# A change to a kernel

A Trainium2 kernel in raw Bass. Each change is traced through the code before it is run; then its result is given, and at the end why.

## The inputs

From the reference program:

~~~python
D_MODEL = 1024
BATCH = 1
SEQ = 1024
DEPTH = 2
CHUNK = 64
N_MIXERS = 2
EPS = 1e-6
RET_HEADS = 4
RET_QK_DIM = D_MODEL // RET_HEADS
RET_V_DIM = 2 * D_MODEL // RET_HEADS
RET_QK_WIDTH = RET_HEADS * RET_QK_DIM
RET_WIDTH = RET_HEADS * RET_V_DIM
ROPE_BASE = 10000.0
ATT_HEADS = 16
ATT_HEAD_DIM = 2 * D_MODEL // ATT_HEADS
ATT_WIDTH = ATT_HEADS * ATT_HEAD_DIM
LEFT_CHUNKS = 8
BAND = (LEFT_CHUNKS + 1) * CHUNK
MAX_REL = 2 * CHUNK
N_RET_LAYERS = (DEPTH + 1) // 2
N_ATT_LAYERS = DEPTH // 2
DEPTH_2 = 1
POOL_WINDOWS = (2, 4, 8, 16)
POOL_WIDTH = D_MODEL // 2
POOL_GROUP = POOL_WIDTH // len(POOL_WINDOWS)
N_HEADS = 8
QK_NOPE = 64
QK_ROPE = 32
QK_HEAD = QK_NOPE + QK_ROPE
V_HEAD = 64
ATTN_WIDTH = N_HEADS * V_HEAD
Q_LORA = D_MODEL // 4
KV_LORA = D_MODEL // 8
MIX_WIDTH = POOL_WIDTH + ATTN_WIDTH
IN_SPLITS = (POOL_WIDTH, POOL_WIDTH, Q_LORA, KV_LORA, QK_ROPE, ATTN_WIDTH)
IN_WIDTH = sum(IN_SPLITS)
ROPE_THETA = 10000.0
Q_BLOCK = 128
def setup_inputs(seed=0):
    out = dict(first_inputs(seed))
    for name, value in second_inputs(seed + 1).items():
        if name != "x":
            out[name + "_2"] = value
    return out
def setup_inputs(seed=0):
    import zlib
    import numpy as np
    out = dict(_drawn_inputs(seed))
    spreads = {}
    factors = {'att_q_g': 8.0,
     'att_k_g': 8.0,
     'att_rel_bias': 2.772,
     'ada_b_2': 6.256,
     'norm_g_2': 6.959,
     'pool_scale_2': 8.0,
     'g_q_lat_2': 8.0,
     'w_uq_2': 5.587,
     'g_kv_lat_2': 8.0,
     'g_qnorm_2': 8.0,
     'g_knorm_2': 8.0}
    for name, (base, spread) in spreads.items():
        noise = np.random.default_rng([zlib.crc32(name.encode()), seed]).standard_normal(out[name].shape)
        drawn = base * np.exp(spread * noise) if base else spread * noise
        out[name] = __import__('jax').numpy.asarray(drawn.astype(out[name].dtype))
    for name, factor in factors.items():
        out[name] = (out[name] * factor).astype(out[name].dtype)
    return out
~~~

## The kernel

This version passes the check below. Parts that the changes do not touch are left out, as marked.

~~~python
from contextlib import ExitStack
import math
import numpy as np
import concourse.bass as bass
from concourse import mybir
F32 = mybir.dt.float32
F32R = mybir.dt.float32r
I32 = mybir.dt.int32
ALU = mybir.AluOpType
ACT = mybir.ActivationFunctionType
AX = mybir.AxisListType
P = 128
D = 1024
# ... lines 14 to 26 left out
LEFT = 4
# ... lines 28 to 30 left out
LH, LQK, LNOPE, LROPE, LV = 8, 96, 64, 32, 64
# ... lines 32 to 36 left out
TWO_PI = 2.0 * math.pi
C1 = 6.28125
C2 = round((TWO_PI - C1) * 2**20) / 2**20
# ... lines 40 to 46 stand in the diff
for _h in range(4):
    BLOCKS[RQK[_h]] = (32 * _h + 8, "F", None, 256)
    BLOCKS[RV[_h]] = (32 * _h, "T", None, 256)
    BLOCKS[RG[_h]] = (32 * _h + 16, "F", "silu", 256)
    BLOCKS[AV[_h]] = (ATT0 + 40 * _h, "T", None, 256)
    BLOCKS[AQ[_h]] = (ATT0 + 40 * _h + 8, "T", "unit", 256)
    BLOCKS[AK[_h]] = (ATT0 + 40 * _h + 16, "T", "unit", 256)
# ... lines 54 to 58 left out
SILU = [s for s in range(32) if BLOCKS[s][2] == "silu"]
UNIT = [s for s in range(32) if BLOCKS[s][2] == "unit"]
QUADS = ("c11", "c21", "c22", "c12")
# ... lines 62 to 78 stand in the diff
        for c in range(4):
            out[l, c] = len(slots)
            slots += [("O", l, c, k) for k in range(PAIRS[l] // 2)]
    return slots, product, out, up
WSLOTS, PRODUCT, OUT, UP = _ring()
VARIANTS = ("a11", "a12", "a22", "s2", "s3", "s1", "s4")
V_AT = {"a11": 0, "a12": 16, "s3": 32, "s4": 48, "s2": 64, "s1": 80, "a22": 96}
# ... lines 86 to 91 stand in the diff
ADA_BLOCKS = (*range(1, 10), *range(13, 18))
O_EARLY = (4, 5, 4)
L_FIRST = 4
LAST = 2
def raw_load(j, s):
    l = 2 if s >= 28 else 1 if s >= 12 else 0
    return 1 + s + 8 * l
# ... lines 99 to 104 left out
def build_program(nc, t):
    with ExitStack() as ctx:
        def sb(name, shape, dt=F32):
            return ctx.enter_context(nc.sbuf_tensor(name, shape, dt))
# ... lines 109 to 116 left out
        eps = sb("eps", [P, 1])
        ccol = sb("ccol", [P, 5, KD])
        st = sb("st", [P, 192])
        gains = sb("gains", [P, 16])
        qk_rows = sb("qk_rows", [P, 2, LROPE])
        cos2 = sb("cos2", [P, NT, HR])
        sin2 = sb("sin2", [P, NT, HR])
        cols = sb("cols", [P, 3, 2, KD])
        norm_col = sb("norm_col", [P, 3, KD])
# ... lines 126 to 132 stand in the diff
        def place(name, at, shape, dt=F32):
            size = 4 * int(np.prod(shape[1:]))
            assert at * 1024 + size <= ARENA * 1024, (name, at, size)
            with ExitStack() as own:
                if at:
                    own.enter_context(nc.sbuf_tensor(f"below_{name}", [P, int(at * 256)], F32))
                return own.enter_context(nc.sbuf_tensor(name, shape, dt))
        x_hi = {v: place(f"{v}_hi", V_AT[v], [P, 4, 512], F32R) for v in VARIANTS}
        x_lo = {v: place(f"{v}_lo", V_AT[v] + 8, [P, 4, 512], F32R) for v in VARIANTS}
        x_raw = {v: place(f"{v}_raw", at, [P, 4, 512]) for v, at in (
# ... lines 143 to 148 stand in the diff
        raw_second = [place(f"raw_second{i}", at, [P, 1024]) for i, at in enumerate((124, 120))]
        m1_second = [place(f"m1_second{l}", at, [P, 1024]) for l, at in enumerate((186, 186, 196))]
        x_in = place("x_in", 164, [P, 4, D])
        xn = place("xn", 180, [P, 4, D])
        x_first = place("x_first", 64, [P, 4, D])
        ada_first = [place(f"ada_first{n}", at, [P, ADA, 512]) for n, at in enumerate((0, 18, 36, 80))]
        acc_first = place("acc_first", 100, [P, 4, 512])
        ang = place("ang", 186, [P, S])
        turns = place("turns", 190, [P, S])
# ... lines 158 to 164 stand in the diff
        sin = place("sin", 200, [P, S])
        r_q = [place(f"r_q{n}", at, [P, 2, S]) for n, at in enumerate((164, 96))]
        r_k = [place(f"r_k{n}", at, [P, 2, S]) for n, at in enumerate((172, 104))]
# ... lines 168 to 223 left out
        ld = [sem(f"raw_in{j}") for j in range(5)]
        second_in = [sem(f"second_in{i}") for i in range(2)]
        w_rounded, w_split, w_used = sem("w_rounded"), sem("w_split"), sem("w_used")
        sums_done = sem("sums_done")
        m1s_done = sem("m1s_done")
        ev = sem("ev")
        p_silu, p_unit = sem("p_silu"), sem("p_unit")
        u_sums, u_roots = sem("u_sums"), sem("u_roots")
        chain = sem("chain")
        stored = {c: sem(f"stored_{c}") for c in QUADS}
# ... lines 234 to 241 left out
        m_in, m_acc, m_red, m_row, m_st = (
# ... lines 243 to 267 left out
        (l_sums, l_roots, l_latok, l_diff, l_ydone, l_yready, l_lturned, l_lhi, l_llo, l_rcopied,
         l_updone, l_upfree, l_sq, l_rr, l_kchain, l_sdone, l_max, l_neg, l_exp, l_rinv, l_prob,
         l_vhi, l_vfree, l_phi, l_half_ok, l_hturned, l_headhi, l_hlow, l_pdone, l_pevac, l_odone, l_added, l_gated) = (
            sem(n) for n in ("l_sums", "l_roots", "l_latok", "l_diff", "l_ydone", "l_yready",
                             "l_lturned", "l_lhi", "l_llo", "l_rcopied", "l_updone", "l_upfree", "l_sq", "l_rr",
# ... lines 273 to 279 stand in the diff
            return 2 * l + a
        def turn_place(a, k):
            return (k + 4) % 8 if a else k
        TURNED_ACT, TURNED_DVE = ((0, 2, 4, 6), (4, 5, 6, 7, 0, 2, 3)), ((1, 3, 5, 7), (1,))
        def turned_evac(engine, l, a, k):
            if k in TURNED_ACT[a]:
                engine.wait_ge(n_act, 11 * l + 4 * a + TURNED_ACT[a].index(k) + 1)
            else:
                engine.wait_ge(n_dve, 5 * l + 4 * a + TURNED_DVE[a].index(k) + 1)
# ... lines 289 to 301 left out
        def set_of(s, i):
            if s in FIRST_BLOCK[0:3]:
                return (0, 0, 2, 3, 0, 3, 2)[i]
            if s - 1 in FIRST_BLOCK[0:3]:
# ... lines 306 to 314 stand in the diff
            nw = BLOCKS[s][3]
            return banks.rearrange("p b (h n) -> p b h n", h=2)[:, :, :, 0:nw]
# ... lines 317 to 334 stand in the diff
                if i < 2 and s - 1 in FIRST_BLOCK[0:3]:
                    return second_quad(s, i)[:, 2 * j:2 * j + 2]
                return raw_quad(SOURCE[i], s)[:, 2 * j:2 * j + 2]
            if kind[0] == "U":
                if kind[1] < 2:
                    return up_part(raw[R11][:, :], kind[1])
                j, e = (R11, R12, R22)[kind[1] // 2], kind[1] % 2
            else:
                _, l, c, k = kind
# ... lines 344 to 348 left out
        def w_ring(ring, n):
            kind = WSLOTS[n]
# ... lines 351 to 358 left out
            if kind[0] == "P":
                nw = BLOCKS[kind[1]][3]
# ... lines 361 to 414 left out
        QUERY_BANK = (2, 6, 0, 2, 6, 0, 2, 6)
        VALUE_BANK = (4, 5, 7, 4, 5, 7, 6, 7)
# ... lines 417 to 445 left out
        def _(sp):
            def load_raw(j, s):
                k0, nw = (4 if j in (R21, R22) else 0), BLOCKS[s][3]
                c0 = nw if j in (R12, R22) else 0
                w0 = BLOCKS[s][0] + k0
                sp.dma_start(raw_quad(j, s), t["w"][w0:w0 + 4, :, c0:c0 + nw].rearrange("k p n -> p k n"))\
                    .then_inc(ld[j], 16)
            def load_second(l, i):
# ... lines 454 to 456 left out
                nw, w0 = BLOCKS[s][3], BLOCKS[s][0] + 4 * i
                sp.dma_start(second_quad(s, i), t["w"][w0:w0 + 4, :, 0:nw].rearrange("k p n -> p k n"))\
                    .then_inc(second_in[i], 16)
            def load_pair(l, p):
                j, _ = raw_pair(l, p)
                w0 = out_rows(l, p)
                sp.dma_start((raw_mix if l == 2 else raw)[j][:, :].rearrange("p (k n) -> p k n", k=2),
                             t["w"][w0:w0 + 2].rearrange("k p n -> p k n")).then_inc(ld[j], 16)
            def load_up(p):
                j, w0 = (R11, R12, R22)[p], MIX0 + 32 + (4, 0, 2)[p]
                sp.dma_start(raw[j][:, :].rearrange("p (k n) -> p k n", k=2),
                             t["w"][w0:w0 + 2].rearrange("k p n -> p k n")).then_inc(ld[j], 16)
            def next_pair(l, p):
                sp.wait_ge(w_split, OUT[l, 0] + 2 * (p - 4) + 2)
                load_pair(l, p)
            def store(s, quad):
                n = SILU.index(s) if s in SILU else UNIT.index(s) if s in UNIT else None
                kind = BLOCKS[s][2]
# ... lines 475 to 497 stand in the diff
                sp.wait_ge(n_turned, 16 if n < 9 else 32)
                sp.dma_start(ada_c[:, :, :], t["ada"][4 + n]).then_inc(m_in, 16)
            def ada_store(n):
                sp.wait_ge(m_row, n + 1)
                sp.dma_start(t["mod"][4 + n:5 + n], m_rowbuf[0:1, :]).then_inc(m_st, 16)
            def x_load(l, a, b):
                src = t["x"] if l == 0 else t["res"]
                m = 4 * a + b
                sp.dma_start(x_in[:, b], src[m * P:(m + 1) * P, :]).then_inc(x_got[b], 16)
            def x_save(l, a, b):
                m = 4 * a + b
# ... lines 509 to 518 stand in the diff
                        elif l < 2:
                            load_pair(l, p)
                        elif p < 3:
# ... lines 522 to 550 stand in the diff
                        after(5)
                    store(s, "c22")
                    store(s, "c12")
                if after:
                    after(6)
            def gate_load(l):
                sp.wait_ge(m_st, 16 * (6 * l + 2))
                sp.dma_start(gate[:, :], t["mod"][6 * l + 4:6 * l + 6, :].rearrange("a n -> (a n)")
                             .partition_broadcast(P)).then_inc(gate_in, 16)
            def col_load(l):
                sp.wait_ge(m_st, 16 * (6 * l + 2))
# ... lines 562 to 866 left out
        def _(pe):
            def product(out, a_hi_, a_lo_, b_hi_, b_lo_, first, last):
                pe.matmul(out, a_hi_, b_hi_, start=first, stop=False, skip_group_check=True)
                pe.matmul(out, a_hi_, b_lo_, start=False, stop=False, skip_group_check=True)
                return pe.matmul(out, a_lo_, b_hi_, start=False, stop=last, skip_group_check=True)
# ... lines 872 to 883 left out
            def bank_wait(s, i):
                if s in FIRST_BLOCK[0:3]:
                    if i < 4 and s > 0:
                        pe.wait_ge(ev, evicted(s - 1, "c12"))
                    if i == 0 and s > 0:
                        pe.wait_ge(o_free, 16 * FIRST_BLOCK.index(s) - 4)
                    if i == 1:
                        pe.wait_ge(m1s_done, s + 1)
                    if i > 3:
                        pe.wait_ge(ev, evicted(s, ("c11", "u2", "c21")[i - 4]))
                    return
                if s - 1 in FIRST_BLOCK[0:3]:
                    if i == 1:
                        pe.wait_ge(m1s_done, s + 1)
                    elif i in (3, 4, 5):
                        pe.wait_ge(ev, evicted(s - 1, {3: "v", 4: "u3", 5: "c12"}[i]))
                    elif i in (2, 6):
                        pe.wait_ge(ev, evicted(s, {2: "c11", 6: "u2"}[i]))
                    return
                if s - 2 in FIRST_BLOCK[0:3] and i < 4:
                    pe.wait_ge(ev, evicted(s - 1, ("u3", "c21", "v", "c12")[i]))
# ... lines 905 to 911 stand in the diff
                if i == 4:
# ... lines 913 to 919 stand in the diff
                added = i == 1 and s - 1 in FIRST_BLOCK[0:3]
                bank_wait(s, i)
                for j in range(2):
                    n = PRODUCT[s, i] + j
                    pe.wait_ge(w_split, n + 1)
                    if s == FIRST_BLOCK[l]:
                        pe.wait_ge(x_split, split_count(l, v, j))
                    hi, lo = w_ring(w_hi, n), w_ring(w_lo, n)
                    for e in range(2):
# ... lines 929 to 933 left out
                        if (s, i, k) == (11, 6, 2):
                            pe.wait_ge(ev, evicted(11, "c21"))
# ... lines 936 to 939 left out
                        for b in range(2 if kind == "F" else 4):
                            cut = slice(b * P, (b + 1) * P)
                            if kind == "F":
                                mm = product(out[:, b], hi[:, e, cut], lo[:, e, cut], x_hi[v][:, k], x_lo[v][:, k],
                                             k == 0 and not added, k == 3)
                            else:
                                mm = product(out[:, b // 2, b % 2], x_hi[v][:, k, cut], x_lo[v][:, k, cut],
# ... lines 947 to 1165 left out
            if LAST > 1:
# ... lines 1167 to 1296 left out
                def l_first_outputs(b):
                    for k in range(L_FIRST):
                        pe.wait_ge(w_split, OUT[2, 0] + k + 1)
                        pe.wait_ge(o_split, o_split_count(2, 0, k // 2))
                        mm = product(ps[:, b], o_tiles(o_hi[2], 2, 0, k, b), o_tiles(o_lo[2], 2, 0, k, b),
# ... lines 1302 to 1340 left out
        def _(act):
            act_links = [0]
            def act_link(ins):
                act_links[0] += 1
                ins.then_inc(act_chain, 1)
# ... lines 1346 to 1352 stand in the diff
                            act.wait_ge(second_in[i], 16 * (FIRST_BLOCK.index(s - 1) + 1))
                    elif j == 0 and i in (0, 1, 6):
                        act.wait_ge(ld[SOURCE[i]], 16 * raw_load(SOURCE[i], s))
                    elif j == 0:
                        act.wait_ge(sums_done, 4 * s + {2: 4, 3: 3, 4: 2, 5: 1}[i])
                elif kind[0] == "U":
                    if kind[1] % 2 == 0:
                        act.wait_ge(ld[(R11, R12, R22)[kind[1] // 2]], 16 * 49)
                else:
                    _, l, q, k = kind
                    slot = q * (PAIRS[l] // 2) + k
                    if slot % 2 == 0:
                        j, count = raw_pair(l, slot // 2)
                        act.wait_ge(ld[j], 16 * count)
                if kind[0] == "U" and kind[1] in (2, 3):
                    act.wait_ge(w_split, product_end(31, 2))
                elif kind[0] == "U":
                    act.wait_ge(w_used, n - RING + 1 - (2 if kind[1] > 3 else 0))
                elif n >= RING:
                    act.wait_ge(w_used, n - RING + 1)
                act.activation(w_ring(w_hi, n), w_source(n), ACT.Copy).then_inc(w_rounded, 1)
            def stats(l, a, b):
                e = 8 * l + 4 * a + b
                src = x_first if l == 0 and a else x_in
# ... lines 1377 to 1384 left out
                act.activation(n_st[:, 1, l, 4 * a + b:4 * a + b + 1], n_st[:, 0, l, 4 * a + b:4 * a + b + 1], ACT.Sqrt,
                               scale=1.0 / D, bias=eps[:, 0:1]).then_inc(n_root, 1)
            def turned(l, a, k):
                act.wait_ge(cols_ready, l + 1)
                act.wait_ge(n_turned, 8 * half_of(l, a) + turn_place(a, k) + 1)
                dst = x_raw[("a11", "a12", "a21", "a22")[2 * a + k // 4]]
                act.activation(dst[:, k % 4], ps[:, 4 + k % 4], ACT.Identity, scale=cols[:, l, 1, k:k + 1],
                               bias=cols[:, l, 0, k:k + 1]).then_inc(n_act, 1)
# ... lines 1393 to 1405 left out
            def o_round_pair(l, a, kp):
                if l == 0:
# ... lines 1408 to 1412 left out
                    for c in range(2):
                        at = 2 * kp + c
                        ins = act.activation(o_hi[0][a][:, at // 4, at % 4], o_raw[0][a][:, at // 4, at % 4], ACT.Identity,
                                             scale=gn_col[:, at:at + 1])
                    ins.then_inc(o_round, 1)
# ... lines 1418 to 1426 left out
                        act.wait_ge(l_gated, 2 * (4 * kp - 5) + a + 1)
                act.activation(o_pair(o_hi[l], l, a, kp), o_pair(o_raw[l], l, a, kp), ACT.Copy).then_inc(o_round, 1)
# ... lines 1429 to 1448 stand in the diff
                    for b in range(3):
                        stats(l, 1, b)
                hi(PRODUCT[s + 1, 0])
                if l:
                    stats(l, 1, 3)
                hi(PRODUCT[s + 1, 0] + 1)
# ... lines 1455 to 1475 left out
                product_slots(s + 1, SECOND_ORDER[2])
            def projections(l, meanwhile=None):
# ... lines 1478 to 1484 stand in the diff
                            elif i > 1:
                                product_slots(s, SECOND_ORDER[i + 1])
                        elif s + 1 < end:
                            product_slots(s + 1, 0)
                        elif l == 2:
# ... lines 1490 to 1498 stand in the diff
                        if i == 6:
                            post(s, "c21")
                        if meanwhile:
                            meanwhile(s, i)
                        if i == 6 and s in ADA_BLOCKS:
                            n = ADA_BLOCKS.index(s)
                            act.wait_ge(m_red, n + 1)
                            if n:
                                act.wait_ge(m_st, 16 * n)
# ... lines 1508 to 1789 left out
        def _(dve):
            links = [0]
            def link(ins):
                links[0] += 1
                ins.then_inc(chain, 1)
                dve.wait_ge(chain, links[0])
            def normalized(l, a, b):
                e = 8 * l + 4 * a + b
                r = n_st[:, 1, l, 4 * a + b:4 * a + b + 1]
                src = x_first if l == 0 and a else x_in
                dve.wait_ge(n_root, e + 1)
                link(dve.reciprocal(r, r))
                dst = x_first if l == 0 and a else xn
                dve.tensor_scalar(dst[:, b], src[:, b], r, None, ALU.mult).then_inc(n_xn, 1)
            def turned(l, a, k):
                dve.wait_ge(n_turned, 8 * half_of(l, a) + turn_place(a, k) + 1)
                dst = x_raw[("a11", "a12", "a21", "a22")[2 * a + k // 4]]
# ... lines 1807 to 1813 left out
            def operand_sum(l, v, c):
                left, op, right = {"s1": ("a21", ALU.add, "a22"), "s2": ("s1", ALU.subtract, "a11"),
# ... lines 1816 to 1823 left out
            def weight_sum(s, n):
                dst, left, right = WEIGHT_SUMS[n]
                dve.wait_ge(sums_done, 4 * s + n)
                if n == 0:
                    dve.wait_ge(ld[R11], 16 * raw_load(R11, s))
                    dve.wait_ge(ld[R12], 16 * raw_load(R12, s))
                    if s:
                        dve.wait_ge(w_split, product_end(s - 1, 5))
                if n == 1:
                    dve.wait_ge(ld[R22], 16 * raw_load(R22, s))
                if n == 2:
                    dve.wait_ge(w_split, product_end(s, 0))
                if n == 3:
                    if s - 1 in FIRST_BLOCK[0:3]:
                        dve.wait_ge(ld[R21], 16 * raw_load(R21, s))
# ... lines 1839 to 1844 stand in the diff
                    "c21": (2, m1s, u3, None), "c22": (5, u3, u3, None), "v": (5, u2, u2, None),
                    "c12": (6, u2, u2, None)}[what]
                dve.wait_ge(w_used, product_end(s, i))
                if what == "u2" and s in FIRST_BLOCK[0:3]:
                    dve.wait_ge(w_split, product_end(s + 1, 1))
                if what == "u2":
                    base = m1_home(s)
                if free:
                    dve.wait_ge(stored[free], 16 * s)
                if what in ("c11", "u2"):
                    dve.wait_ge(m1s_done, s + 1)
                dve.wait_ge(ev, evicted(s, what) - 1)
                if what == "c11" and s - 1 in FIRST_BLOCK[0:3]:
                    dve.tensor_copy(quad_tile(c11, s), product_banks(s, 1)).then_inc(ev, 1)
                    return
# ... lines 1860 to 1876 stand in the diff
                c = ccol[:, 3 if which == 2 else 0]
                if third == 0:
# ... lines 1879 to 1881 left out
                for k in ((0, 1, 2), (3, 4, 5), (6, 7))[third]:
                    other = ada_c[:, KD] if k == 0 else acc[:, :]
                    ins = dve.scalar_tensor_tensor(acc[:, :], ada_c[:, k], c[:, k:k + 1], other, ALU.mult, ALU.add)
                    if k < KD - 1:
                        link(ins)
                    else:
                        ins.then_inc(m_acc, 1)
            def first_block(l):
# ... lines 1890 to 1918 left out
                evict(s, "c22")
                evict(s, "v")
            def projections(l, meanwhile=None):
# ... lines 1922 to 1936 stand in the diff
                    evict(s, "c11")
# ... lines 1938 to 1968 stand in the diff
                n = 16 * l + 4 * q + b
                cut = slice(512 * c, 512 * c + 512)
                if b == 3:
                    dve.wait_ge(w_used, out_end(l, q))
# ... lines 1973 to 1978 left out
                dve.tensor_tensor(o_tmp[:, n % 2], ps[:, 4 * (q % 2) + b], gate[:, cut], ALU.mult).then_inc(o_free, 1)
# ... lines 1980 to 1982 left out
                dve.tensor_tensor(x_in[:, b, cut], x_in[:, b, cut], o_tmp[:, n % 2], ALU.add).then_inc(o_x, 1)
            def o_split_pair(l, a, kp):
                dve.wait_ge(o_round, o_split_count(l, a, kp))
                if l == 0:
                    for c in range(2):
                        at = 2 * kp + c
                        ins = dve.scalar_tensor_tensor(
# ... lines 1990 to 2457 left out
    bias = np.concatenate([ab.reshape(18, 1, 1, 512), np.zeros((18, P - 1, 1, 512), np.float32)], 1)
# ... lines 2459 to 2491 left out
def kernel(**inputs):
# ... lines 2493 to 2499 left out
    t["res"] = nc.dram_tensor("res", (S, D), F32, kind="Internal").ap()
# ... lines 2501 to 2506 left out
~~~

## The check

Each version is built for the chip and then run in the instruction-level simulator with its race detector on. The run must end, and the outputs must be finite and agree with the reference within bounds. A version can fail by a data race, a semaphore race, a deadlock, NaN or inf, wrong values, a read of memory that it has not written, or a refusal by the build. The simulator fills memory that was never written with NaN and refuses most reads of bytes that still belong to an earlier tile.

## Change 1, to the kernel above

~~~diff
--- before.py
+++ after.py
@@ -40,7 +40,7 @@
 C3 = TWO_PI - C1 - C2
 MAGIC = 1.5 * 2**23
 RQK, RV, RG = (0, 2, 4, 5), (1, 3, 6, 7), (8, 9, 10, 11)
-AV, AQ, AK, AG = (12, 17, 26, 27), (18, 20, 22, 24), (19, 21, 23, 25), (13, 14, 15, 16)
+AV, AQ, AK, AG = (12, 17, 18, 27), (19, 21, 23, 25), (20, 22, 24, 26), (13, 14, 15, 16)
 LU, LAT, LGP, LGA = 28, 29, 30, 31
 FIRST_BLOCK = (0, 12, 28, 32)
 BLOCKS = {}
@@ -62,17 +62,26 @@
 RING = 4
 PAIRS = (32, 32, 16)
 SECOND_ORDER = (0, 1, 4, 3, 2, 5, 6)
+WIDE = AQ
+WIDE_ORDER = (0, 3, 1, 4, 5, 2, 6)
+def wide_of(s):
+    return s if s in WIDE else s - 1 if s - 1 in WIDE else None
 def product_order(l):
     first = FIRST_BLOCK[l]
     second = [(first + 1, i) for i in SECOND_ORDER]
     start = [(first, 0), second[0], (first, 1), second[1]] + [(first, i) for i in range(2, 7)] + second[2:]
-    return start + [(s, i) for s in range(first + 2, FIRST_BLOCK[l + 1]) for i in range(7)]
+    rest = [s for s in range(first + 2, FIRST_BLOCK[l + 1]) if s - 1 not in WIDE]
+    return start + [(s, i) for s in rest for i in (WIDE_ORDER if s in WIDE else range(7))]
 def _ring():
     slots, product, out, up = [], {}, {}, []
     for l in range(3):
         for s, i in product_order(l):
             product[s, i] = len(slots)
-            slots += [("P", s, i, j) for j in range(2)]
+            if s in WIDE:
+                product[s + 1, i] = len(slots)
+                slots += [("W", s, i, k) for k in range(4)]
+            else:
+                slots += [("P", s, i, j) for j in range(2)]
         if l == 2:
             up = [len(slots) + n for n in range(6)]
             slots += [("U", n) for n in range(6)]
@@ -86,6 +95,7 @@
 SUM_ORDER = (("s1", 0), ("s2", 0), ("s1", 1), ("s4", 0), ("s2", 1), ("s3", 0), ("s4", 1), ("s3", 1))
 R11, R12, R21, R22, RX = range(5)
 SOURCE = (R11, R21, R21, R11, R12, RX, R22)
+WIDE_SUMS = (0, 2, 1, 3)
 WEIGHT_SUMS = ((RX, R12, R11), (R12, R22, R12), (R11, R22, RX), (R21, R21, R11))
 A_PIECES = ((0, 0), (1, 0), (0, 1), (1, 1))
 ORDER = (0, 4, 1, 5, 2, 6, 3, 7)
@@ -126,7 +136,7 @@
         gn_col = sb("gn_col", [P, 16])
         n_st = sb("n_st", [P, 2, 3, NT])
         r_st = sb("r_st", [P, 2, RH * NT])
-        u_st = sb("u_st", [P, 2, 4, 8])
+        u_st = (sb("u_st", [P, 2, 4, 8]), r_st[:, :, :].rearrange("p a (q m) -> p a q m", q=4))
         ps = ctx.enter_context(nc.psum_tensor("ps", [P, 8, 512], F32))
         psf = ps[:, :, :].rearrange("p b n -> p (b n)")
         ARENA = 204
@@ -143,6 +153,10 @@
             ("a11", 32), ("a12", 56), ("a21", 40), ("a22", 80), ("s1", 88), ("s2", 48), ("s3", 40), ("s4", 56))}
         m1s, c11, u2, u3 = (place(n, 112 + 4 * k, [P, 1024]) for k, n in enumerate(("m1s", "c11", "u2", "u3")))
         quads = {"c11": c11, "c21": m1s, "c22": u3, "c12": u2}
+        m1s_k, c11_k, u2_k, u3_k = (place(n, at, [P, 1024]) for n, at in (
+            ("m1s_k", 176), ("c11_k", 152), ("u2_k", 180), ("u3_k", 156)))
+        quads_k = {"c11": c11_k, "c21": m1s_k, "c22": u3_k, "c12": u2_k}
+        raw_wide = [place(f"raw_wide{j}", at, [P, 4, 512]) for j, at in enumerate((184, 192, 144, 168, 160))]
         w_hi = place("w_hi", 128, [P, RING, 512], F32R)
         w_lo = place("w_lo", 136, [P, RING, 512], F32R)
         raw = [place(f"raw{j}", 144 + 4 * j, [P, 1024]) for j in range(5)]
@@ -158,7 +172,7 @@
         ada_c = place("ada_c", 164, [P, ADA, 512])
         acc = place("acc", 182, [P, 512])
         m_rowbuf = place("m_rowbuf", 184, [P, 512])
-        u_sq = place("u_sq", 196, [P, 1024])
+        u_sq = place("u_sq", 200, [P, 1024])
         gate = place("gate", 196, [P, D])
         o_tmp = place("o_tmp", 200, [P, 2, 512])
         cos = place("cos", 196, [P, S])
@@ -273,7 +287,7 @@
                              "l_kchain", "l_sdone", "l_max", "l_neg", "l_exp", "l_rinv",
                              "l_prob", "l_vhi", "l_vfree", "l_phi", "l_half_ok", "l_hturned", "l_headhi", "l_hlow", "l_pdone", "l_pevac", "l_odone", "l_added", "l_gated"))
         def product_end(s, i):
-            return PRODUCT[s, i] + 2
+            return PRODUCT[s, i] + (2 if wide_of(s) is None else 4)
         def out_end(l, c):
             return OUT[l, c] + PAIRS[l] // 2
         def half_of(l, a):
@@ -306,9 +320,24 @@
                 return (1, 1, 1, 3, 0, 2, 3)[i]
             return (2 * (s % 2) + (0, 1, 2, 3, 0, 1, 0)[i]) % 4
         EV = {"c11": 1, "u2": 2, "u3": 3, "c21": 4, "c22": 5, "v": 6, "c12": 7}
+        EV_WIDE = {"u2": 1, "c11": 3, "u3": 5, "c22": 7, "c21": 9, "c12": 12}
         def evicted(s, what):
-            return 7 * s + EV[what]
+            w = wide_of(s)
+            if w is None:
+                return 7 * s + EV[what]
+            return 7 * w + EV_WIDE[what] + (0 if s == w else 2 if what == "c12" else 1)
+        def unit_count(s, quad):
+            w = wide_of(s)
+            return 8 * WIDE.index(w) + 2 * ("c11", "c22", "c21", "c12").index(quad) + (s - w) + 1
+        def quad_buf(s, quad):
+            return quads_k[quad] if s - 1 in WIDE else quads[quad]
+        def wide_bank(s, i):
+            return 4 * ((WIDE_ORDER.index(i) + WIDE.index(s) + 1) % 2)
         def product_banks(s, i):
+            w = wide_of(s)
+            if w is not None:
+                b = wide_bank(w, i)
+                return ps[:, b:b + 4, 256 * (s - w):256 * (s - w) + 256]
             banks = ps[:, 2 * set_of(s, i):2 * set_of(s, i) + 2, :]
             if BLOCKS[s][1] == "F":
                 return banks
@@ -317,18 +346,25 @@
         def quad_tile(buf, s):
             if BLOCKS[s][1] == "F":
                 return buf[:, :].rearrange("p (b n) -> p b n", b=2)
+            if wide_of(s) is not None:
+                return buf[:, :].rearrange("p (b n) -> p b n", b=4)
             nw = BLOCKS[s][3]
             return buf[:, 0:4 * nw].rearrange("p (b h n) -> p b h n", b=2, h=2)
         def raw_quad(j, s):
+            w = wide_of(s)
+            if w is not None:
+                return raw_wide[j][:, :, 256 * (s - w):256 * (s - w) + 256]
             return raw[j][:, 0:4 * BLOCKS[s][3]].rearrange("p (k n) -> p k n", k=4)
         def second_quad(s, i):
             return raw_second[i][:, 0:4 * BLOCKS[s][3]].rearrange("p (k n) -> p k n", k=4)
         def m1_home(s):
-            return m1_second[FIRST_BLOCK.index(s - 1)] if s - 1 in FIRST_BLOCK[0:3] else m1s
+            return m1_second[FIRST_BLOCK.index(s - 1)] if s - 1 in FIRST_BLOCK[0:3] else quad_buf(s, "c21")
         def ada_bank(s):
             return 2 * set_of(s, 4 if s - 1 in FIRST_BLOCK[0:3] else 3)
         def w_source(n):
             kind = WSLOTS[n]
+            if kind[0] == "W":
+                return raw_wide[SOURCE[kind[2]]][:, kind[3]]
             if kind[0] == "P":
                 _, s, i, j = kind
                 nw = BLOCKS[s][3]
@@ -475,23 +511,23 @@
                 if kind == "silu":
                     sp.wait_ge(p_silu, 4 * n + QUADS.index(quad) + 1)
                 elif kind == "unit":
-                    sp.wait_ge(p_unit, 4 * n + QUADS.index(quad) + 1)
+                    sp.wait_ge(p_unit, unit_count(s, quad))
                 else:
                     sp.wait_ge(ev, evicted(s, quad))
                 a, c = int(quad[1]) - 1, int(quad[2]) - 1
-                buf = quad_tile(quads[quad], s)
+                buf = quad_tile(quad_buf(s, quad), s)
                 if BLOCKS[s][1] == "F":
                     rows, columns = slice(256 * c, 256 * c + 256), slice(512 * a, 512 * a + 512)
                     src = buf
                 else:
                     nw = BLOCKS[s][3]
                     rows, columns = slice(512 * a, 512 * a + 512), slice(nw * c, nw * c + nw)
-                    src = quads[quad][:, 0:4 * nw].rearrange("p (b n) -> p b n", b=4)
+                    src = quad_buf(s, quad)[:, 0:4 * nw].rearrange("p (b n) -> p b n", b=4)
                 sp.dma_start(rows_of(s)[rows, columns].rearrange("(b p) n -> p b n", p=P), src)\
                     .then_inc(stored[quad], 16)
             def in_memory(s):
                 for quad in QUADS:
-                    sp.wait_ge(stored[quad], 16 * (s + 1))
+                    sp.wait_ge(stored[quad], 16 * (s + (2 if s in WIDE else 1)))
             def ada_load(n):
                 if n:
                     sp.wait_ge(m_acc, n)
@@ -509,10 +545,51 @@
                 sp.wait_ge(o_x, 16 * l + 8 * a + 4 + b + 1)
                 sp.dma_start((t["res"] if l < LAST else t["out"])[m * P:(m + 1) * P, :], x_in[:, b])\
                     .then_inc(x_saved[b], 16)
+            def wide_store(s, quad):
+                for e in range(2):
+                    store(s + e, quad)
+            def wide_load(j, s):
+                for e in range(2):
+                    load_raw(j, s + e)
+            def wide_block(s, early):
+                following = s + 2 in WIDE
+                if s - 1 in UNIT:
+                    wide_store(s - 2, "c21")
+                sp.wait_ge(w_split, product_end(s, 3))
+                if following:
+                    wide_load(R11, s + 2)
+                if s - 1 in UNIT:
+                    wide_store(s - 2, "c12")
+                sp.wait_ge(w_split, product_end(s, 4))
+                if following:
+                    wide_load(R12, s + 2)
+                wide_store(s, "c11")
+                sp.wait_ge(w_split, product_end(s, 2))
+                if following:
+                    wide_load(R21, s + 2)
+                else:
+                    load_raw(R11, s + 2)
+                    load_raw(R12, s + 2)
+                    sp.wait_ge(stored["c11"], 16 * (s + 2))
+                    load_raw(R21, s + 2)
+                wide_store(s, "c22")
+                sp.wait_ge(w_split, product_end(s, 6))
+                if following:
+                    wide_load(R22, s + 2)
+                    return
+                early[s + 2]()
+                sp.wait_ge(stored["c22"], 16 * (s + 2))
+                load_raw(R22, s + 2)
+                wide_store(s, "c21")
+                wide_store(s, "c12")
             def projections(l, early=None, after=None):
                 first, end = FIRST_BLOCK[l], FIRST_BLOCK[l + 1]
                 for s in range(first, end):
                     last = s == end - 1
+                    if s in WIDE:
+                        wide_block(s, early)
+                    if wide_of(s) is not None:
+                        continue
                     def reload(j, p):
                         if not last:
                             load_raw(j, s + 1)
@@ -522,29 +599,40 @@
                             load_up(p)
                     if s - 1 in ADA_BLOCKS:
                         ada_store(ADA_BLOCKS.index(s - 1))
-                    if early and s in early:
+                    if early and s in early and s - 1 not in UNIT:
                         early[s]()
+                    if s + 1 in WIDE:
+                        sp.wait_ge(m_st, 16 * 14)
+                        wide_load(R11, s + 1)
+                        wide_load(R12, s + 1)
+                        wide_load(R22, s + 1)
                     if s == 1:
                         late_loads()
                     if last and after:
                         after(0)
                         after(1)
                     sp.wait_ge(w_split, product_end(s, 2))
-                    reload(R21, 3)
+                    if s + 1 not in WIDE:
+                        reload(R21, 3)
                     store(s, "c11")
                     if last and after:
                         after(2)
                     sp.wait_ge(w_split, product_end(s, 3))
-                    reload(R11, 0)
+                    if s + 1 not in WIDE:
+                        reload(R11, 0)
                     if last and after:
                         after(3)
                     sp.wait_ge(w_split, product_end(s, 4))
-                    reload(R12, 1)
+                    if s + 1 in WIDE:
+                        wide_load(R21, s + 1)
+                    else:
+                        reload(R12, 1)
                     if last and after:
                         after(4)
                     store(s, "c21")
                     sp.wait_ge(w_split, product_end(s, 6))
-                    reload(R22, 2)
+                    if s + 1 not in WIDE:
+                        reload(R22, 2)
                     if s + 1 in ADA_BLOCKS:
                         ada_load(ADA_BLOCKS.index(s + 1))
                     if last and after:
@@ -905,7 +993,9 @@
                     if i == 0 and s - 1 in ADA_BLOCKS:
                         pe.wait_ge(m_row, ADA_BLOCKS.index(s - 1) + 1)
                     return
-                if i < 4:
+                if i < 4 and s - 1 in UNIT:
+                    pe.wait_ge(ev, evicted(s - 1, ("c21", "c21", "c12", "c12")[i]))
+                elif i < 4:
                     pe.wait_ge(ev, evicted(s - 1, ("c21", "u2", "c12", "v")[i]))
                 if i == 1 and s - 1 in ADA_BLOCKS:
                     pe.wait_ge(m_row, ADA_BLOCKS.index(s - 1) + 1)
@@ -913,7 +1003,28 @@
                     pe.wait_ge(m1s_done, s + 1)
                 if i > 4:
                     pe.wait_ge(ev, evicted(s, "c11" if i == 5 else "u3"))
+            def wide_product(s, i):
+                v, b0 = VARIANTS[i], wide_bank(s, i)
+                if i == 0:
+                    pe.wait_ge(ev, evicted(s - 1, "c21"))
+                elif i == 3:
+                    pe.wait_ge(ev, evicted(s - 1, "c12"))
+                elif i == 1:
+                    pe.wait_ge(m1s_done, s + 2)
+                else:
+                    pe.wait_ge(ev, evicted(s + 1, {4: "u2", 5: "c11", 2: "u3", 6: "c22"}[i]))
+                for k in range(4):
+                    n = PRODUCT[s, i] + k
+                    pe.wait_ge(w_split, n + 1)
+                    for b in range(4):
+                        cut = slice(b * P, (b + 1) * P)
+                        mm = product(ps[:, b0 + b], x_hi[v][:, k, cut], x_lo[v][:, k, cut], w_hi[:, n % RING],
+                                     w_lo[:, n % RING], k == 0 and i in (0, 3, 5), k == 3)
+                    mm.then_inc(w_used, 1)
             def block_product(l, s, i):
+                if s in WIDE:
+                    wide_product(s, i)
+                    return
                 v = VARIANTS[i]
                 kind, nw = BLOCKS[s][1], BLOCKS[s][3]
                 out = product_banks(s, i)
@@ -1346,7 +1457,13 @@
                 act.wait_ge(act_chain, act_links[0])
             def hi(n):
                 kind = WSLOTS[n]
-                if kind[0] == "P":
+                if kind[0] == "W":
+                    _, s, i, k = kind
+                    if k == 0 and i in (0, 1, 6):
+                        act.wait_ge(ld[SOURCE[i]], 16 * raw_load(SOURCE[i], s + 1))
+                    elif k == 0:
+                        act.wait_ge(sums_done, 4 * s + {2: 8, 3: 4, 4: 6, 5: 2}[i])
+                elif kind[0] == "P":
                     _, s, i, j = kind
                     if i < 2 and s - 1 in FIRST_BLOCK[0:3]:
                         if j == 0:
@@ -1429,20 +1546,35 @@
             def m1s_copy(s):
                 act.wait_ge(w_used, product_end(s, 0))
                 if s - 1 not in FIRST_BLOCK[0:3]:
-                    act.wait_ge(stored["c21"], 16 * s)
+                    act.wait_ge(stored["c21"], 16 * (s if wide_of(s) is None else wide_of(s)))
                 act.activation(quad_tile(m1_home(s), s), product_banks(s, 0), ACT.Copy).then_inc(m1s_done, 1)
             def post(s, quad):
                 if s in SILU:
                     act.wait_ge(ev, evicted(s, quad))
                     act.activation(quads[quad][:, :], quads[quad][:, :], ACT.Silu).then_inc(p_silu, 1)
                 elif s in UNIT:
-                    q = QUADS.index(quad)
-                    act.wait_ge(u_sums, 4 * UNIT.index(s) + q + 1)
-                    act.activation(u_st[:, 1, q], u_st[:, 0, q], ACT.Sqrt, scale=1.0 / P, bias=eps[:, 0:1])\
+                    q, e = QUADS.index(quad), s - wide_of(s)
+                    act.wait_ge(u_sums, unit_count(s, quad))
+                    act.activation(u_st[e][:, 1, q], u_st[e][:, 0, q], ACT.Sqrt, scale=1.0 / P, bias=eps[:, 0:1])\
                         .then_inc(u_roots, 1)
             def product_slots(s, i):
-                for j in range(2):
+                for j in range(2 if wide_of(s) is None else 4):
                     hi(PRODUCT[s, i] + j)
+            def wide_block(s):
+                for p, i in enumerate(WIDE_ORDER):
+                    if p == 1:
+                        for e in range(2):
+                            m1s_copy(s + e)
+                    ahead = PRODUCT[s, i] + RING
+                    hi(ahead)
+                    hi(ahead + 1)
+                    quad = {0: "c12", 3: "c11", 5: "c22", 6: "c21"}.get(p)
+                    if quad and (p or s - 1 in UNIT):
+                        for e in range(2):
+                            post(s + e if p else s + e - 2, quad)
+                    if p < 6 or s + 2 in WIDE:
+                        hi(ahead + 2)
+                        hi(ahead + 3)
             def first_block(l):
                 s = FIRST_BLOCK[l]
                 if l:
@@ -1478,7 +1610,9 @@
                 first_block(l)
                 first, end = FIRST_BLOCK[l] + 1, FIRST_BLOCK[l + 1]
                 for s in range(first, end):
-                    for i in range(7):
+                    if s in WIDE:
+                        wide_block(s)
+                    for i in range(7 if wide_of(s) is None else 0):
                         if i < 6:
                             if s > first:
                                 product_slots(s, i + 1)
@@ -1490,9 +1624,12 @@
                             hi(UP[0])
                         if i == 1 and s > first:
                             m1s_copy(s)
-                        if i == 0 and s > first:
+                        if i == 0 and s > first and s - 1 not in UNIT:
                             post(s - 1, "c22")
-                        if i == 1 and s > first:
+                        if i == 1 and s > first and s - 1 not in UNIT:
+                            post(s - 1, "c12")
+                        if i == 1 and s - 1 in UNIT:
+                            post(s - 2, "c12")
                             post(s - 1, "c12")
                         if i == 3:
                             post(s, "c11")
@@ -1839,6 +1976,73 @@
                     dve.wait_ge(w_split, product_end(s, 1))
                 dve.tensor_tensor(raw_quad(dst, s), raw_quad(left, s), raw_quad(right, s), ALU.subtract)\
                     .then_inc(sums_done, 1)
+            def wide_sum(s, n):
+                dst, left, right = WEIGHT_SUMS[n]
+                at = WIDE_SUMS.index(n)
+                dve.wait_ge(sums_done, 4 * s + 2 * at)
+                if n == 0:
+                    dve.wait_ge(ld[R11], 16 * raw_load(R11, s + 1))
+                    dve.wait_ge(ld[R12], 16 * raw_load(R12, s + 1))
+                    dve.wait_ge(w_split, product_end(s - 1, 5))
+                if n == 2:
+                    dve.wait_ge(ld[R22], 16 * raw_load(R22, s + 1))
+                    dve.wait_ge(w_split, product_end(s, 0))
+                if n == 3:
+                    dve.wait_ge(ld[R21], 16 * raw_load(R21, s + 1))
+                    dve.wait_ge(w_split, product_end(s, 1))
+                dve.tensor_tensor(raw_wide[dst][:, :, :], raw_wide[left][:, :, :], raw_wide[right][:, :, :],
+                                  ALU.subtract).then_inc(sums_done, 2)
+            def wide_evict(s, what):
+                i, quad, base, free = {
+                    "u2": (3, "c12", "c21", "c12"), "c11": (1, "c11", None, "c11"), "u3": (4, "c22", "c21", "c22"),
+                    "c22": (5, "c22", "c22", None), "c21": (2, "c21", "c21", None), "c12": (6, "c12", "c12", None)}[what]
+                dve.wait_ge(w_used, product_end(s, i))
+                if what == "u2":
+                    dve.wait_ge(m1s_done, s + 2)
+                if free:
+                    dve.wait_ge(stored[free], 16 * s)
+                for e in range(2):
+                    banks, out = product_banks(s + e, i), quad_tile(quad_buf(s + e, quad), s + e)
+                    if base is None:
+                        ins = dve.tensor_copy(out, banks)
+                    else:
+                        if base == quad and e == 0:
+                            dve.wait_ge(ev, evicted(s, what) - (2 if what == "c12" else 1))
+                        ins = dve.tensor_tensor(out, quad_tile(quad_buf(s + e, base), s + e), banks, ALU.add)
+                    ins.then_inc(ev, 2 if what == "c12" else 1)
+            def wide_block(s):
+                if s - 1 in UNIT:
+                    wide_evict(s - 2, "c12")
+                else:
+                    evict(s - 1, "c12")
+                    wide_sum(s, 0)
+                wide_sum(s, 2)
+                if s - 1 in UNIT:
+                    unit_sums(s - 2, "c12")
+                    unit_sums(s - 1, "c12")
+                    unit_scale(s - 2, "c12")
+                    unit_scale(s - 1, "c12")
+                wide_sum(s, 1)
+                wide_evict(s, "u2")
+                wide_sum(s, 3)
+                wide_evict(s, "c11")
+                for e in range(2):
+                    unit_sums(s + e, "c11")
+                for e in range(2):
+                    unit_scale(s + e, "c11")
+                wide_evict(s, "u3")
+                if s + 2 in WIDE:
+                    wide_sum(s + 2, 0)
+                wide_evict(s, "c22")
+                for e in range(2):
+                    unit_sums(s + e, "c22")
+                for e in range(2):
+                    unit_scale(s + e, "c22")
+                wide_evict(s, "c21")
+                for e in range(2):
+                    unit_sums(s + e, "c21")
+                for e in range(2):
+                    unit_scale(s + e, "c21")
             def evict(s, what):
                 i, buf, base, free = {
                     "c11": (1, c11, m1s, "c11"), "u2": (3, u2, m1s, "c12"), "u3": (4, u3, u2, "c22"),
@@ -1860,17 +2064,17 @@
                 dve.tensor_tensor(quad_tile(buf, s), quad_tile(base, s), product_banks(s, i), ALU.add)\
                     .then_inc(ev, 1)
             def unit_sums(s, quad):
-                q = QUADS.index(quad)
+                q, e, whole = QUADS.index(quad), s - wide_of(s), quad_buf(s, quad)
                 dve.wait_ge(ev, evicted(s, quad))
-                link(dve.tensor_tensor(u_sq[:, :], quads[quad][:, :], quads[quad][:, :], ALU.mult))
-                dve.tensor_reduce(u_st[:, 0, q], u_sq[:, :].rearrange("p (m n) -> p m n", m=8), AX.X, ALU.add)\
+                link(dve.tensor_tensor(u_sq[:, :], whole[:, :], whole[:, :], ALU.mult))
+                dve.tensor_reduce(u_st[e][:, 0, q], u_sq[:, :].rearrange("p (m n) -> p m n", m=8), AX.X, ALU.add)\
                     .then_inc(u_sums, 1)
             def unit_scale(s, quad):
-                q = QUADS.index(quad)
-                dve.wait_ge(u_roots, 4 * UNIT.index(s) + q + 1)
-                link(dve.reciprocal(u_st[:, 1, q], u_st[:, 1, q]))
-                whole = quads[quad][:, :].rearrange("p (m n) -> p m n", m=8)
-                dve.tensor_tensor(whole, whole, u_st[:, 1, q].unsqueeze(2).to_broadcast([P, 8, P]), ALU.mult)\
+                q, e = QUADS.index(quad), s - wide_of(s)
+                dve.wait_ge(u_roots, unit_count(s, quad))
+                link(dve.reciprocal(u_st[e][:, 1, q], u_st[e][:, 1, q]))
+                whole = quad_buf(s, quad)[:, :].rearrange("p (m n) -> p m n", m=8)
+                dve.tensor_tensor(whole, whole, u_st[e][:, 1, q].unsqueeze(2).to_broadcast([P, 8, P]), ALU.mult)\
                     .then_inc(p_unit, 1)
             def modulation(n, third):
                 which = (0, 0, 1, 1, 1, 1, 1, 1, 2, 2, 2, 2, 2, 2)[n]
@@ -1922,15 +2126,22 @@
                 first_block(l)
                 first, end = FIRST_BLOCK[l] + 1, FIRST_BLOCK[l + 1]
                 for s in range(first, end):
-                    before, unit = s - 1 in UNIT, s in UNIT
+                    if s in WIDE:
+                        wide_block(s)
+                    if wide_of(s) is not None:
+                        continue
+                    before = s - 1 in UNIT
                     piece = ADA_BLOCKS.index(s) if s in ADA_BLOCKS else None
-                    evict(s - 1, "c12")
+                    if before:
+                        wide_evict(s - 2, "c12")
+                    else:
+                        evict(s - 1, "c12")
                     for n in range(2 if s == first else 0, 4):
                         weight_sum(s, n)
                     if meanwhile:
                         meanwhile(s, 0)
                     if before:
-                        unit_scale(s - 1, "c22")
+                        unit_sums(s - 2, "c12")
                         unit_sums(s - 1, "c12")
                     if piece is not None:
                         modulation(piece, 0)
@@ -1938,31 +2149,23 @@
                     if meanwhile:
                         meanwhile(s, 1)
                     if before:
+                        unit_scale(s - 2, "c12")
                         unit_scale(s - 1, "c12")
-                    if unit:
-                        unit_sums(s, "c11")
                     if piece is not None:
                         modulation(piece, 1)
                     evict(s, "u2")
                     if meanwhile:
                         meanwhile(s, 2)
-                    if unit:
-                        unit_scale(s, "c11")
                     if piece is not None:
                         modulation(piece, 2)
                     evict(s, "u3")
                     evict(s, "c21")
-                    if unit:
-                        unit_sums(s, "c21")
                     if meanwhile:
                         meanwhile(s, 3)
                     evict(s, "c22")
                     evict(s, "v")
                     if meanwhile:
                         meanwhile(s, 4)
-                    if unit:
-                        unit_scale(s, "c21")
-                        unit_sums(s, "c22")
                 evict(end - 1, "c12")
             def output_tile(l, q, b):
                 a, c = divmod(q, 2)
~~~

### Trace

1. Hunks in order.
- AV/AQ/AK are renumbered: AQ = (19,21,23,25), AK = (20,22,24,26), so UNIT is 19..26.
- `WIDE = AQ`, `WIDE_ORDER = (0,3,1,4,5,2,6)`; `_ring` gives a pair four "W" slots per product. `WIDE_SUMS = (0,2,1,3)`.
- `u_st` becomes a pair, its second half a view of `r_st`. New tiles: `m1s_k` at 176, `c11_k` 152, `u2_k` 180, `u3_k` 156, and `raw_wide` at 184, 192, 144, 168, 160. `u_sq` moves to 200.
- `product_end`, `evicted`, `unit_count`, `quad_buf`, `wide_bank`, `product_banks`, `quad_tile`, `raw_quad`, `m1_home` and `w_source` gain wide cases.
- SP: `store`, `in_memory`, `wide_store`, `wide_load`, `wide_block`, and prefetch in block 18 (`ld`, `stored`, `w_split`, `m_st`).
- PE: `bank_wait` after UNIT, `wide_product`.
- ACT: `hi` for "W", `m1s_copy`, `post`, `product_slots`, `wide_block`.
- DVE: `wide_sum`, `wide_evict`, `wide_block`, unit helpers, `projections`.

2. Arena. Each `raw_wide` is 4*512*4 = 8 KiB: R11 184-192, R12 192-200, R21 144-152, R22 168-176, RX 160-168. The 4 KiB tiles fill 152-160 and 176-184, and `u_sq` ends at 204 = ARENA. No overlap among the wide tiles.

3. Does the block 18 prefetch hit live modulation bytes? `ada_c` is 164-182, `acc` 182-184, `m_rowbuf` 184-186. Piece 13 belongs to block 17, and `sp.wait_ge(m_st, 16 * 14)` follows its row store, so those readers are finished. R21 at 144-152 lies on the old `raw[R11]` and `raw[R12]`; its load follows `product_end(18, 4)`, after normal products 3 and 4 and after sum 3. That closes.

4. PSUM for pair 19: wide_bank is 4 for positions 0, 2, 4, 6 and 0 for positions 1, 3, 5. Product 0 starts banks 4-7 and product 1 adds onto it; product 3 starts banks 0-3, and 4 and 2 add; product 5 restarts banks 4-7, and 6 adds. This gives c11 = M0+M1, u2 = M0+M3, u3 = u2+M4, c21 = u3+M2, c22 = u3+M5, c12 = u2+M5+M6. `start` on k == 0 for i in (0, 3, 5) suits this, with one group per bank.

5. Bank waits. Product 1 waits `m1s_done, s + 2`; 4, 5, 2, 6 wait u2, c11, u3, c22 of s+1. Pair 21 begins in bank 0 after c21 of 20, then bank 4 after c12 of 20. Pair 25 has c21 in banks 4-7 and c12 in 0-3. Block 27 uses banks 4, 6, 0, 2 for products 0-3, which matches `("c21", "c21", "c12", "c12")[i]`. For pair 19, block 18 evicts u2 (6,7) before c21 (4,5), so c21 frees 4-7. These agree.

6. `ev`: pair w counts u2 1,2; c11 3,4; u3 5,6; c22 7,8; c21 9,10; c12 12,14. The c12 eviction waits 7w+10, and the total 14 equals two normal blocks. No slip.

7. `sums_done`: order 0, 2, 1, 3, two each. ACT waits 4 for i=3, 6 for i=4, 2 for i=5, 8 for i=2. These match SOURCE: R11 from sum 2, R12 from sum 1, RX from sum 0, R21 from sum 3.

8. Is each raw tile reloaded only after its last reader? `WEIGHT_SUMS` is ((RX,R12,R11), (R12,R22,R12), (R11,R22,RX), (R21,R21,R11)), so sum 3 reads R11 as its right operand. R12 was read by sums 0 and 1 and product 4, and reloads after `product_end(s, 4)`. R21 reloads after product 2, which needs sum 3. R22 reloads after 6, with sums 1 and 2 earlier. Those three hold. R11 remains.

9. R11 for s = 19, with base b = PRODUCT[19,0]. Slots: product 0 b..b+3, product 3 b+4..b+7, product 1 b+8..b+11. SP does `sp.wait_ge(w_split, product_end(s, 3))`, value b+8, then `wide_load(R11, s + 2)`. For s = 19 the earlier `wide_store` is skipped because 18 is not in UNIT. `raw_quad(R11, 21)` is a half of the same `raw_wide[0]` at 184-192.

DVE does `wide_sum(s, 3)` after `wide_evict(s, "u2")`, and it does `dve.wait_ge(w_split, product_end(s, 1))`, value b+12. It then reads `raw_wide[R11]`. The write is released at b+8, while the read cannot begin before b+12.

10. Does any other wait hold the load back? SP's chain to it has no `sums_done`, no u2 or c21 of pair 19, and nothing from product 1. Product 3's own split needs only sum 2 (`sums_done` 4). In normal blocks product 2 precedes product 3, so sum 3 had finished when R11 was reloaded; `WIDE_ORDER` moves product 2 to position 5 and removes that implication. The read and the DMA write are unordered.

The same happens at s = 21 and 23. There SP first waits for c21 of the previous pair, which again does not depend on sum 3 of this pair. At s = 25 R11 is loaded after product 2, which is ordered.

11. A second place: in block 18 SP issues `wide_load(R12, 19)` and `wide_load(R22, 19)` after `m_st`. Are the loads for 18 known to have been consumed? DVE waits `ld[R12]` and `ld[R22]` for 18 in `weight_sum`, and no printed SP wait follows those sums. The skill's DMA page warns that two DMAs in flight on one semaphore can meet a wait together, so a semaphore race is possible here. R11 is covered, since ACT waits its load for 18 before producing row 14. For R12 and R22 the loads for 18 were issued before SP waited on c12 of block 17, so in time they have probably landed.

12. Remaining places. `in_memory` counts both stores of a pair. `unit_count` runs c11, c22, c21, c12, as DVE does. Whether `early` has only key 27 in this range and what it does is left out. `u_st[1]` aliasing `r_st` depends on left-out retention code that serves layer 0.

13. Weighing: the R11 overwrite is unordered on every schedule, and its window opens four ring slots before the reader may start. The R12/R22 increment overlap of step 11 comes earlier in the program but is less certain. The forecast is a data race on `raw_wide[R11]` between the load for block 21 and sum 3 of pair 19.

Verdict before the run: it fails with a data race (chance of passing: 5 in 100).

### Result

The version failed with a semaphore race.

~~~text
SemaphoreRace: SP (I-656) increments semaphore 101:raw_in1 from 432 to 448 and is not ordered after DVE (I-24967)'s wait for it >= 432, which can be met by SP (I-642) (incremented it to 432) and also by this update: on hardware the wait may pass after either.
~~~

## Trying a fix

Step 11 found this: 432 is 16 * 27, block 18's R12 load, awaited by `weight_sum(18, 0)`; SP (I-656) is `wide_load(R12, 19)`. The prefetch must follow both raw-tile waits, at `sums_done` 74. Steps 9 and 10 found the separate R11 overwrite, which needs sum 3.

~~~diff
--- before.py
+++ after.py
@@ -557,10 +557,10 @@
                     wide_store(s - 2, "c21")
                 sp.wait_ge(w_split, product_end(s, 3))
-                if following:
-                    wide_load(R11, s + 2)
                 if s - 1 in UNIT:
                     wide_store(s - 2, "c12")
                 sp.wait_ge(w_split, product_end(s, 4))
                 if following:
+                    sp.wait_ge(sums_done, 4 * s + 8)
+                    wide_load(R11, s + 2)
                     wide_load(R12, s + 2)
                 wide_store(s, "c11")
@@ -604,4 +604,5 @@
                     if s + 1 in WIDE:
                         sp.wait_ge(m_st, 16 * 14)
+                        sp.wait_ge(sums_done, 4 * s + 2)
                         wide_load(R11, s + 1)
                         wide_load(R12, s + 1)
~~~

At 74, sums 0 and 1 of block 18 have passed their waits on R11, R12 and R22, so the later increments are ordered. Count `4 * s + 8` puts the R11 reload after sum 3. That wait follows the previous pair's c12 store, because eviction of u2 needs that store; placed earlier it would deadlock. The remaining risk lies in `early[27]`, now before two stores, and in left-out users of the reused arena bytes. Chance of passing: 66 in 100.

The patched version failed with a data race.

~~~text
RaceCondition: Single-core race (core 0)
WRITE(u_sq) without proper synchronization with prior op READ(u_sq) which is DVE instruction #718, but this WRITE is only synchronized with DVE instructions through #717.
Prior Instruction I-25035 : DVE TensorReduce wait:S[chain]>=182 out=[dt.float32@u_st_set:[[64, 128], [1, 8]]] in=[dt.float32@u_sq_set:[[1024, 128], [128, 8], [1, 128]]] op=AluOpType.add axis=AxisListType.X  update:S[u_sums]++1
Current Instruction I-25037 : DVE TensorTensor wait:S[ev]>=137 out=[dt.float32@u_sq_set:[[1024, 128], [1, 1024]]] in=[dt.float32@c11_k_set:[[1024, 128], [1, 1024]], dt.float32@c11_k_set:[[1024, 128], [1, 1024]]] op=AluOpType.mult  update:S[chain]++1
~~~

### A second try, on top of the first

The first fault is gone; a fault it hid now shows. I-25035 is the reduce of `unit_sums(19, "c11")`, reading `u_sq` and raising `u_sums` to 1. I-25037 is the multiply of `unit_sums(20, "c11")`: it waits for `ev` 137, which is 7 * 19 + 4, and overwrites `u_sq`. The link to `chain` 182 orders only the first multiply, #717, so the reduce, #718, may still be reading. The change's `for e in range(2)` loops put two such calls together; formerly other linked work stood between them. The repair must wait for the previous reduce. `unit_count` runs in the order of the DVE calls, so waiting for it less one inside `unit_sums` covers every quadrant, and the c12 pairs in both block paths.

~~~diff
--- before.py
+++ after.py
@@ -2067,4 +2067,5 @@
             def unit_sums(s, quad):
                 q, e, whole = QUADS.index(quad), s - wide_of(s), quad_buf(s, quad)
+                dve.wait_ge(u_sums, unit_count(s, quad) - 1)
                 dve.wait_ge(ev, evicted(s, quad))
                 link(dve.tensor_tensor(u_sq[:, :], whole[:, :], whole[:, :], ALU.mult))
~~~

Counts run from 1 to 32 in call order: c11, c22, c21, then c12 in the next block, each for both halves. The first call waits for 0 and every later one for an increment already issued by DVE, so no deadlock arises. `u_st` halves differ within a pair, and reuse follows `u_roots`. The risk left is another hidden fault: the unread `early[27]`, `in_memory` counts, or left-out users of the reused bytes. Chance of passing: 66 in 100.

The patched version passed the check.

The run bears out the order around `raw_in1` and `u_sq`. It was in the simulator; the patched version was not run on a chip. The patch cures both reported faults. The R11 hunk closes steps 9 and 10, but no run tested it alone. The first try's list of remaining risks missed the `u_sq` write. The patch orders more than the faults ask: R11's reload now also stands behind product 4, and R12's behind sum 3, which does not read R12. The wide blocks and the prefetch remain.

## Why change 1 failed

An increment that a `>=` wait did not count is safe when it is ordered after the wait, or after the increments that the wait counted. The `evicted(17, "c12")` and `m_st` waits supply neither. Before the change, R12 was reloaded after `product_end(18, 4)`; product 4 needs sum 1, behind the same DVE wait.

A chip can be harmed: the Trainium skill's DMA page says increments of two DMAs in flight on one semaphore can fill a count before the earlier data has landed. `weight_sum` would then read stale R12. How often this would happen on a chip was not measured.

The second fault has its own rule: program order on DVE does not make a scratch tile free. Its next write needs a wait that covers its last reader, here the reduce and not the multiply. The `unit_scale` calls between the old `unit_sums` calls supplied it: each waits for `u_roots`, which ACT raises only after the earlier reduce has raised `u_sums`. The runs do not show whether a chip would meet this second fault.

The trace in hindsight. Step 11 reached the place and the mechanism, but called it "possible" because the loads "in time they have probably landed". That is elapsed time, not an order. Computing `raw_load(R12, 18)` = 27 would have shown that DVE's wait is for 432, where the next 16 increments begin; what was missing is a line that orders the new load after that wait or after the load that it counts. Step 13 then ranked this fault below the later one as "less certain", although its missing order also holds on every schedule and block 18 comes before pair 19.

The fault of steps 9 and 10 was not reported, because the first run stopped earlier. The patched version has it mended as well.

The trace did not reach the `u_sq` fault. Step 1 lists the unit helpers and step 2 places the tile, but no step asks what orders the second `unit_sums` of a pair after the first one's reduce.

To carry over. When a prefetch is moved earlier on a counting DMA semaphore, find a wait that has seen the previous count in full and the line that orders the new load after that wait. Having probably landed is not such a line, and such a gap ranks by its place in the program. When calls that share a scratch tile are brought together, find the wait that covers the tile's last reader.
